# A change to a kernel

A Trainium2 kernel in raw Bass. Each change is traced through the code before it is run; then its result is given, and at the end why.

## The inputs

From the reference program:

~~~python
D_MODEL = 1024
BATCH = 1
SEQ = 2048
DEPTH = 1
CHUNK = 64
Q_BLOCK = 128
EPS = 1e-6
NEG_INF = -1e30
ATT_HEADS = 8
ATT_KV_HEADS = 2
ATT_HEAD_DIM = 64
ATT_Q_WIDTH = ATT_HEADS * ATT_HEAD_DIM
ATT_KV_WIDTH = ATT_KV_HEADS * ATT_HEAD_DIM
IDX_HEADS = 8
IDX_DIM = 32
TOPK_MAX = 256
ROPE_THETA = 500000.0
ROPE_FRACTION = 4
MLSTM_HEADS = 4
MLSTM_HEAD_DIM = 128
MLSTM_WIDTH = MLSTM_HEADS * MLSTM_HEAD_DIM
CONV_WIDTH = 4
N_GROUPS = 4
EXPERTS_PER_GROUP = 8
N_EXPERTS = N_GROUPS * EXPERTS_PER_GROUP
TOP_K_EXPERTS = 2
D_EXPERT = 512
MOE_BLOCK = 128
SPLIT_SIZES = (ATT_Q_WIDTH, ATT_KV_WIDTH, ATT_KV_WIDTH,
               IDX_HEADS * IDX_DIM, IDX_DIM, IDX_HEADS,
               MLSTM_WIDTH, MLSTM_WIDTH, MLSTM_WIDTH, MLSTM_WIDTH,
               MLSTM_HEADS, MLSTM_HEADS,
               D_MODEL, D_MODEL)
D_IN_PROJ = sum(SPLIT_SIZES)
kernel_name = 'hybrid_dsa_mlstm_hmoe_block'
~~~

The reference program's inputs, by name, type and shape:

~~~text
x: float32 [1, 2048, 1024]
positions: int32 [1, 2048]
g_norm_mix: float32 [1, 1024]
w_in: float32 [1, 1024, 5168]
g_q_att: float32 [1, 64]
g_k_att: float32 [1, 64]
w_conv_mlstm: float32 [1, 4, 1024]
b_conv_mlstm: float32 [1, 1024]
b_igate: float32 [1, 4]
b_fgate: float32 [1, 4]
g_norm_mlstm_out: float32 [1, 512]
w_proj_att: float32 [1, 512, 1024]
w_proj_mlstm: float32 [1, 512, 1024]
w_out: float32 [1, 1024, 1024]
g_norm_moe: float32 [1, 1024]
w_router_group: float32 [1, 1024, 4]
b_router_group: float32 [1, 4]
w_router_expert: float32 [1, 1024, 32]
b_router_expert: float32 [1, 32]
w_exp_gate: float32 [1, 32, 1024, 512]
w_exp_up: float32 [1, 32, 1024, 512]
w_exp_down: float32 [1, 32, 512, 1024]
~~~

## The kernel

This version passes the check below. Parts that the changes do not touch are left out, as marked.

~~~python
from contextlib import ExitStack
import concourse.bass as bass
from concourse import mybir
import numpy as np
F32 = mybir.dt.float32
F32R = mybir.dt.float32r
BF16 = mybir.dt.bfloat16
I32 = mybir.dt.int32
U32 = mybir.dt.uint32
ALU = mybir.AluOpType
ACT = mybir.ActivationFunctionType
AX = mybir.AxisListType
P = 128
SEQ, DM = 2048, 1024
NT = SEQ // P
KT = DM // P
NCH = SEQ // 512
# ... lines 18 to 20 left out
AH, AKV, AD = 8, 2, 64
IH, ID = 8, 32
TOPK = 256
CONV = 4
MH, MD = 4, 128
NG, EG, DE = 4, 8, 512
# ... lines 27 to 42 left out
        self.eng, self.sem, self.done, self.at, self.k = eng, sem, 0, 0, 0
# ... lines 44 to 48 left out
        self.at, self.k = at, 0
    def end(self, trips, per):
        assert self.k == per, (self.k, per)
        self.done, self.at, self.k = self.done + trips * per, 0, 0
class Prog:
# ... lines 54 to 69 left out
        def sem(name):
            held.append(nc.alloc_semaphore(prefix + name))
            if name in first:
                nc.gpsimd.sem_inc(held[-1], START)
            return held[-1]
        c.callback(release)
        return sem
    def dram(self, name, shape, dt=F32):
        kw = {} if self.kind == "Internal" else {"kind": self.kind}
        self.d[name] = self.nc.dram_tensor(name, shape, dt, **kw).ap()
        return self.d[name]
# ... lines 81 to 88 left out
    return [float(np.float32(np.float64(ROPE_THETA) ** (-2.0 * j / 16))) for j in range(8)]
# ... lines 90 to 100 stand in the diff
        o = sb("out", [P, 2, HS])
        ps = c.enter_context(nc.psum_tensor("b_ps", [P, 2, 2, HS], F32))
        y_in = [sem(f"y{k}") for k in range(4)]
# ... lines 104 to 109 stand in the diff
        block = c.enter_context(nc.Block())
        def tiles(eng, weights, rest):
            weights(0, 0, 0)
            with eng.Fori(0, KT // 2) as t:
# ... lines 114 to 116 left out
                    weights(2 * t + 2, 0, t + 1)
# ... lines 118 to 128 stand in the diff
                for k, name in ((0, "w_proj_att"), (1, "w_proj_mlstm")):
# ... lines 130 to 132 left out
            def gates(m, b, t):
                for s in range(2):
                    sp.wait_ge(o_ok, 2 * m + (s + 1))
                    for k in range(2):
                        sp.dma_start(gt[:, s, k, :], pg.d["projT"][bass.ds(C_GA + k * DM + m * P, P), s * HS:(s + 1) * HS]
                                     ).then_inc(g_in[s], 16)
# ... lines 139 to 146 stand in the diff
                act.wait_ge(mm, 4 * t + (2 * b + 1))
                nc.scalar.copy(w_hi[:, b, :, :], raw[:, b, :, :]).then_inc(wh_ok, 1)
            def gates(m, b, t):
                for s in range(2):
                    act.wait_ge(g_in[s], 32 * m + 32)
                    nc.scalar.activation(gt[:, s, :, :], gt[:, s, :, :], ACT.Sigmoid).then_inc(sg_ok, 1)
            tiles(act, weights, gates)
        @block.vector
# ... lines 155 to 162 stand in the diff
                nc.vector.tensor_tensor(w_lo[:, b, :, :], raw[:, b, :, :], w_hi[:, b, :, :].bitcast(F32), ALU.subtract).then_inc(wl_ok, 1)
# ... lines 164 to 173 left out
        def _(pe):
            pe.sem_inc(mm, FREE_MM)
            pe.wait_ge(y_l, 8)
            with pe.Fori(0, KT // 2) as t:
                for b in range(2):
                    m = 2 * t + b
                    pe.wait_ge(wl_ok, m + 1 + START)
                    for s in range(2):
                        pe.wait_ge(a_ok, 2 * m + (s + 1))
                        for br in range(2):
                            for k in range(4 * br, 4 * br + 4):
                                for r, (w, y) in enumerate(((w_hi, y_hi), (w_hi, y_lo), (w_lo, y_hi))):
                                    for q in range(2):
                                        at = s * HS + q * 512
# ... lines 188 to 198 left out
def output_and_router(pg):
# ... lines 200 to 203 left out
    with ExitStack() as c:
        sb = lambda n, s, d=F32: c.enter_context(nc.sbuf_tensor("o_" + n, s, d))
        sem = pg.semaphores(c, "o_", "lg_ok lg_ps ml xn_ok xt_ok")
# ... lines 207 to 210 left out
        X, XN, XT, SQ = sb("x", [P, 2, DM]), sb("xn", [P, 2, DM]), sb("xT", [P, 2, KT, P]), sb("sq", [P, DM])
        G = sb("gain", [P, DM])
        WR = sb("wr", [P, KT, NR])
        LG = sb("lg", [P, NT, NR])
# ... lines 215 to 225 left out
        (consts, setup, wh, wl, mh, ml, mm, x1_ok, sq_ok, rt_ok, rs_ok, xn_ok, tr, xt_ok, lg_ps, lg_ok, lg_st) = (sem(n) for n in (
            "consts", "setup", "wh", "wl", "mh", "ml", "mm", "x1_ok", "sq_ok", "rt_ok", "rs_ok", "xn_ok", "tr", "xt_ok", "lg_ps", "lg_ok", "lg_st"))
# ... lines 228 to 368 left out
def route(pg):
# ... lines 370 to 375 left out
    with ExitStack() as c:
        sb = lambda n, s, d=F32: c.enter_context(nc.sbuf_tensor("r_" + n, s, d))
        sem = pg.semaphores(c, "r_")
        LG, BI = sb("lg", [P, NT, NR]), sb("bias", [P, 1, NR])
        gm, gs, ge = sb("gm", [P, NT, 1]), sb("gs", [P, NT, 1]), sb("ge", [P, NT, NG])
# ... lines 381 to 401 left out
        loads, setup, setup_d, own, ex_in, ex_ok, pe_in, pe_ok, out_ok, zst, st = (sem(n) for n in (
            "loads", "setup", "setup_d", "own", "ex_in", "ex_ok", "pe_in", "pe_ok", "out_ok", "zst", "st"))
# ... lines 404 to 523 left out
        sb = lambda n, s, d=F32: c.enter_context(nc.sbuf_tensor("e_" + n, s, d))
        sem = pg.semaphores(c, "e_", "y_ps ya_ok yv_ok")
# ... lines 526 to 532 left out
        Y = sb("y", [P, DM])
# ... lines 534 to 543 left out
        (be_in, setup, gh, gl, dh, dl, xt_ps, xh_ok, xl_ok, gu_ps, sg_ok, h_ok, ht_ps, hh_ok, hl_ok, y_ps, ya_ok, yv_ok) = (
            sem(n) for n in ("be_in", "setup", "gate_up_hi", "gate_up_lo", "down_hi", "down_lo", "xt_ps", "xh_ok", "xl_ok", "gu_ps", "sg_ok", "h_ok", "ht_ps",
                             "hh_ok", "hl_ok", "y_ps", "ya_ok", "yv_ok"))
        ix_ok = sem("ix_ok")
        ix_in, x_in, y_st = pg.sw_sem("e_ix_in"), pg.sw_sem("e_x_in"), pg.sw_sem("e_y_st", primed=True)
# ... lines 549 to 607 left out
            def store(n):
                pool.wait_ge(ya_ok, n + 1 + START)
                pool.wait_ge(yv_ok, n + 1 + START)
                pool.dma_start(yb_d[bass.ds(n * P, P), :], Y[:, :]).then_inc(y_st, 16)
# ... lines 612 to 763 left out
def combine(pg):
    nc = pg.nc
    with ExitStack() as c:
        sb = lambda n, s, d=F32: c.enter_context(nc.sbuf_tensor("c_" + n, s, d))
        sem = pg.semaphores(c, "c_")
        SL, GA = sb("sl", [P, 2, NT], I32), sb("ga", [P, 2, NT])
        X, Y = sb("x", [P, 4, DM]), sb("y", [P, 4, 2, DM])
        consts, a_ok, o_ok = sem("consts"), sem("a"), sem("o")
        x_in = [sem(f"x{b}") for b in range(4)]
        y_in = [pg.sw_sem(f"y_gathered{b}") for b in range(4)]
# ... lines 774 to 824 left out
ORDER = (6, 7, 8, 4, 0, 1, 2, 3, 5)
# ... lines 826 to 838 left out
        sem = pg.semaphores(c, from_start="p1_h p1_lo p1_rt p1_tr")
# ... lines 840 to 919 left out
    sb = lambda n, s, d=F32: c.enter_context(nc.sbuf_tensor("a_" + n, s, d))
    TAB, CE = sb("tables", [P, 4, SEQ]), sb("expanded", [P, 2, 4, P])
    X, T1, T2, SQ = sb("x", [P, 3, 512]), sb("t1", [P, 2, 512]), sb("t2", [P, 512]), sb("sq", [P, 3, 512])
    HI, LO = sb("hi", [P, 2, 512], F32R), sb("lo", [P, 2, 512], F32R)
    turn_a, turn_i, same = sb("turn_heads", [P, P]), sb("turn_index", [P, P]), sb("same_head", [P, P])
# ... lines 925 to 931 left out
    (loads, setup, sin_arg, sin_ok, ce_ok, wh_ok, wl_ok, unit_ok, x_ok, ev_ok, t1_ok, rot_ok, t2_ok, aux_ps, aux_ok, y_ok, hi_ok, lo_ok, own_v, own_p) = (
        sem("a_" + n) for n in ("loads", "setup", "sin_arg", "sin_ok", "expanded_ok", "w_hi_ok", "w_lo_ok", "unit_ok", "x_ok", "unit_out_ok", "t1_ok",
                                "rot_ok", "t2_ok", "aux_ps", "aux_ok", "y_ok", "hi_ok", "lo_ok", "own_v", "own_p"))
# ... lines 935 to 947 left out
        def load(m):
            sp.wait_ge(wl_ok, m)
            sp.dma_start(w_raw[:, :, :], w_v[:, :, ORDER[m] * P:(ORDER[m] + 1) * P]).then_inc(w_in, 16)
        def store(u):
            tile, q = ORDER[u // NCH], u % NCH
            if u >= ROPED:
                sp.wait_ge(aux_ok, u + 9)
                sp.dma_start(pg.d["v"][:, 4 * q:4 * q + 4, :, :], T1[:, u % 2, :].rearrange("p (t v d) -> p t v d", v=AKV, d=AD)).then_inc(v_st[u % 2], 16)
                return
            sp.wait_ge(hi_ok, u + 1)
            sp.wait_ge(lo_ok, u + 1)
            for s, part in enumerate((HI, LO)):
                if u < IDX:
                    out = pg.d["iq_parts"][s, (tile - 6) * P:(tile - 5) * P, cols(q)]
                elif u < KEY:
                    out = pg.d["ik_parts"][s, :, cols(q)]
                elif tile == 4:
                    out = pg.d["k_parts"][s, :, cols(q)]
                else:
                    out = pg.d["q_parts"][s, tile * P:(tile + 1) * P, cols(q)]
                rows = ID if IDX <= u < KEY else P
                sp.dma_start(out, part[0:rows, u % 2, :].bitcast(F32)).then_inc(hl_st[u % 2], 16)
# ... lines 970 to 993 left out
        own = Steps(pool, own_p)
# ... lines 995 to 1128 left out
        own = Steps(dve, own_v)
# ... lines 1130 to 1180 left out
        for part, turn in ((KH, TURN1), (KL, TURN1), (KH, TURN2), (KL, TURN2), (K, TURN3)):
# ... lines 1182 to 1203 left out
SCORE_STEPS = [(n, h, lo, hi) for quad in QUADS for _, n in quad for h in range(IH) for lo, hi in pieces(n)]
# ... lines 1205 to 1231 left out
def tail_and_index(pg, h_hi, h_lo):
# ... lines 1233 to 1235 left out
    with ExitStack() as c:
        sb = lambda n, s, d=F32: c.enter_context(nc.sbuf_tensor("x_" + n, s, d))
        sem = pg.semaphores(c, "x_")
# ... lines 1239 to 1242 left out
        S, R, G = sb("score", [P, 4, SEQ]), sb("relu", [P, 2, 1024]), sb("above", [P, SEQ], BF16)
# ... lines 1244 to 1249 left out
        w_in, loads, setup, iw_ok = (sem(n) for n in ("w_in", "loads", "setup", "iw_ok"))
# ... lines 1251 to 1254 left out
        z_ok, relu_ok, sum_ok, sg_ok, flip_ok, cand_ok, act_cnt, t_ok, back_ok, m_ok, mb_ok, own_s = (sem(n) for n in (
            "z_ok", "relu_ok", "sum_ok", "sign_ok", "flip_ok", "cand_ok", "act_cnt", "t_ok", "back_ok", "m_ok", "mb_ok", "own"))
# ... lines 1257 to 1260 left out
        MB = [S[:, j, 0:SEQ // 2].bitcast(BF16) for j in range(4)]
# ... lines 1262 to 1268 left out
            def load(m):
                at, w = cols(m)
                if m:
                    sp.wait_ge(wl_ok, m)
                sp.dma_start(w_raw[:, :, 0:w], w_v[:, :, at:at + w]).then_inc(w_in, 16)
            def store(u):
                at, w = cols(u // NCH)
                sp.wait_ge(ev_ok, u + 1)
                sp.dma_start(proj[at:at + w, (u % NCH) * 512:(u % NCH + 1) * 512], out_t[0:w, u % 2, :]).then_inc(stored[u % 2], 16)
# ... lines 1278 to 1293 left out
            def load(x):
                if x >= 2:
                    pool.wait_ge(z_ok, sum(IH * len(pieces(n)) for n in BLOCKS[:x - 1]))
                src = pg.d["iq_parts"].rearrange("s (h d) n -> s d h n", d=ID)
                for k in range(4):
                    pool.dma_start(IQ[k * ID:(k + 1) * ID, x % 2, :, :].bitcast(F32), src[k // 2, :, :, BLOCKS[x] * P:(BLOCKS[x] + 1) * P]
                                   ).then_inc(iq_in[x % 2], 16)
            def store(x, j):
                n = BLOCKS[x]
                pool.wait_ge(mb_ok, x + 1)
                pool.dma_start(mask_d[n][:, 0:width(n)], MB[j][:, 0:width(n)]).then_inc(mask_st[j], 16)
# ... lines 1305 to 1324 left out
        def _(pe):
# ... lines 1326 to 1345 left out
            def z(k):
                n, h, lo, hi = SCORE_STEPS[k]
# ... lines 1348 to 1379 left out
        def _(act):
# ... lines 1381 to 1387 left out
            def out(u):
                w = cols(u // NCH)[1]
                act.wait_ge(unit_ok, u + 1)
                if u >= 2:
                    act.wait_ge(stored[u % 2], 16 * (u // 2))
                nc.scalar.copy(out_t[0:w, u % 2, :], ps[0:w, u % 4, :]).then_inc(ev_ok, 1)
# ... lines 1394 to 1401 left out
            def relu(k):
                n, h, lo, hi = SCORE_STEPS[k]
# ... lines 1404 to 1561 left out
def attend_and_recur(pg):
# ... lines 1563 to 1568 stand in the diff
    R4, E1, HALO = AH // AKV, MD + 1, CONV - 1
    KS_SCALE = MD ** -0.5
    AHEAD, RING = 4, 6
    STEPS = [(n, v) for n in range(NT) for v in range(AKV)]
    FIRST = [sum(n + 1 for n, _ in STEPS[:s]) for s in range(len(STEPS) + 1)]
    FLAT = FIRST[-1]
    at_nm, at_st, at = {0: 0}, {}, 1
    for s, (n, v) in enumerate(STEPS):
        for j in range(n + 1):
            at_st[s, j], at = at, at + 1
            if j == 0 and s + 1 < len(STEPS):
                at_nm[s + 1], at = at, at + 1
    def parts(n):
        return [(a, min(width(n), a + 512)) for a in range(0, width(n), 512)]
# ... lines 1583 to 1610 stand in the diff
        bi, bf, one = (sb("g_" + n, [RW, 1]) for n in ("bi", "bf", "one"))
        ends, car, gx, gdec = sb("g_ends", [RW, 2]), sb("g_car", [RW, 2]), sb("g_x", [RW, 1]), sb("g_dec", [RW, 1])
        E4, C4, C2 = sb("g_E4", [MH, NT, 2]), sb("g_C4", [MH, NT + 1]), sb("g_C2", [MH, NT, 2])
        COL = sb("g_cols", [P, 4, MH, NT])
        U, CY, TH = sb("v_U", [P, 3, HALO + 512]), sb("v_Y", [P, 3, 512]), sb("v_T", [P, 2, 512])
        wt, bt = sb("v_w", [P, CONV, 2 * MH]), sb("v_b", [P, 2 * MH])
        X, MN, WI = sb("m_X", [P, 2, 4, MH, P]), sb("m_MN", [P, 2, MH, P]), sb("m_WI", [P, 2, MH, P])
        DEC, CAUS = sb("m_DEC", [P, MH, NT]), sb("m_caus", [P, P])
        QW, AR, MP, KW, T1, T2, SQ = (sb("m_" + n, [P, MH, P]) for n in ("QW", "AR", "PT", "KW", "T1", "T2", "SQ"))
# ... lines 1620 to 1622 left out
# ... lines 1623 to 1634 stand in the diff
        c_in, pad, y0_ok, tap_ok, th_ok, cy_ok = (sem("u_" + n) for n in ("in", "pad", "y0_ok", "tap_ok", "th_ok", "out_ok"))
# ... lines 1636 to 1646 left out
        def _(sp):
            def load(n):
                src = pg.d["q_parts"].rearrange("s (h d) n -> s d h n", d=AD)[:, :, :, n * P:(n + 1) * P]
                for k in range(2):
                    sp.dma_start(Q[k * AD:(k + 1) * AD, n % 4, :, :].bitcast(F32), src[0]).then_inc(q_in[n % 4], 16)
                sp.dma_start(Q2[0:AD, n % 4, :, :].bitcast(F32), src[1]).then_inc(q_in[n % 4], 16)
                if n >= 2:
                    sp.dma_start(MB[:, n % 4, 0:width(n)], pg.d["mask"][n][:, 0:width(n)]).then_inc(mk_in[n % 4], 16)
            def load_unit(j):
# ... lines 1656 to 1658 left out
                lo = max(0, q * 512 - HALO)
# ... lines 1660 to 1665 left out
            def load_chunk(k):
                b, at = k % 2, slice(k * P, (k + 1) * P)
# ... lines 1668 to 1671 left out
                for z in range(2):
                    sp.dma_start(X[:, b, z, :, :], qk_d[z * MH:(z + 1) * MH, :, at].rearrange("h p n -> p h n")).then_inc(x_in[b], 16)
                for z, row in ((2, C_MV), (3, C_MO)):
# ... lines 1675 to 1710 stand in the diff
                    sp.dma_start(wi_d, gW[:, 1, :]).then_inc(g_dma, 16)
                    sp.dma_start(dec_d.rearrange("o r -> r o"), gdec[:, :]).then_inc(g_dma, 16)
                    sp.wait_ge(g_dma, 112)
                    sp.dma_start(DEC[:, :, :].rearrange("p h c -> p (h c)"), dec_d[0].partition_broadcast(P)).then_inc(m_in, 16)
                j = unit_at(f, 4)
                if j is not None:
                    store_unit(j)
                    if j + 3 < len(UNITS_AT):
                        load_unit(j + 3)
# ... lines 1720 to 1744 stand in the diff
            g = nc.gpsimd
            own = Steps(pool, setup)
            identity(nc, pool, idb[:, :], idb_ok)
# ... lines 1748 to 1754 left out
            for n in range(2):
                own(g.memset(MB[:, n, 0:width(n)], 0.0))
                own(g.memset(MB[0:AD, n, width(n) - AD:width(n)], NEG))
# ... lines 1758 to 1766 stand in the diff
                    pool.wait_ge(st_ok, at_nm[s - RING] + 1)
                for h in range(R4):
                    last = g.tensor_scalar(D[:, s % RING, h, :], idf[:, :], nmx[:, s % RING, h:h + 1], None, ALU.mult)
                last.then_inc(d_ok, 1)
            def side(f):
                k = chunk_at(f, -4)
                if k is not None:
                    pool.wait_ge(x_in[k % 2], 96 * (k // 2 + 1))
                    if k:
                        pool.wait_ge(n_ps, k)
                    g.tensor_tensor(QW[:, :, :], X[:, k % 2, 0], WI[:, k % 2], ALU.mult).then_inc(qw_ok, 1)
                k = chunk_at(f, 7)
                if k is not None:
                    pool.wait_ge(n_ps, k + 1)
                    if k:
                        pool.wait_ge(cn_ok, k)
                    else:
                        pool.wait_ge(m_in, 32)
                    g.tensor_tensor(CN[:, :, :], CN[:, :, :], DEC[:, :, k:k + 1].broadcast_to([P, MH, E1]), ALU.mult).then_inc(cs_ok, 1)
                k = chunk_at(f, 11)
                if k is not None:
                    pool.wait_ge(t1_ok, k + 1)
                    if k:
                        pool.wait_ge(yt_ps, k)
                    g.tensor_tensor(T2[:, :, :], T1[:, :, :], GN[:, :, :], ALU.mult).then_inc(h_ok, 1)
# ... lines 1792 to 1797 stand in the diff
# ... lines 1798 to 1809 left out
        def _(pe):
            made = 0
            def logits(s, x):
                n, v = STEPS[s]
# ... lines 1814 to 1822 stand in the diff
                if u >= 2:
                    pe.wait_ge(p_ok, u - 1)
                nc.tensor.matmul(ST[:, u % 2, :], ROW[:, :], D[:, s % RING, :, :].rearrange("p h n -> p (h n)"),
                                 start=True, stop=True).then_inc(st_ok, 1)
            def logits_t(s, j):
                n, v = STEPS[s]
                u = at_st[s, j]
                if j == 0:
                    pe.wait_ge(p_ok, at_nm[s] + 1)
                    if v == 0:
                        if n >= 2:
                            pe.wait_ge(mk_in[n % 4], mask_loads(n))
# ... lines 1835 to 1853 stand in the diff
                        last = nc.tensor.transpose(B2[:, 0, z * RW:(z + 1) * RW], gW[:, z, :], idf[0:RW, 0:RW])
                    last.then_inc(g_tr, 1)
                k = chunk_at(f, 0)
# ... lines 1857 to 1887 left out
                k = chunk_at(f, 9)
                if k is not None:
                    pe.wait_ge(n1_ok, k + 1)
# ... lines 1891 to 1911 stand in the diff
                x = 0
                for j in range(n + 1):
# ... lines 1914 to 1919 left out
                    while x < due(s, j):
                        logits(s + AHEAD, x)
                        made, x = made + 1, x + 1
# ... lines 1923 to 1927 left out
        def _(act):
            a = nc.scalar
            def shift_row(s):
                n, v = STEPS[s]
                act.wait_ge(st_ok, at_nm[s] + 1)
# ... lines 1933 to 1939 stand in the diff
                    a.activation(gdec[:, :], gdec[:, :], ACT.Exp).then_inc(g_ex, 1)
# ... lines 1941 to 1946 stand in the diff
                    a.activation(CY[:, b, :], U[:, b, 0:512], ACT.Identity, scale=wt[:, 0, m:m + 1], bias=bt[:, m:m + 1]).then_inc(y0_ok, 1)
                j = unit_at(f, 1)
                if j is not None:
# ... lines 1950 to 1967 left out
                if k is not None:
# ... lines 1969 to 1971 left out
                    a.copy(hv(N1[:, :, :]), wide).then_inc(n1_ok, 1)
# ... lines 1973 to 1985 stand in the diff
                    u, f = at_st[s, j], FIRST[s] + j
                    act.wait_ge(st_ok, u + 1)
                    if f >= 3:
                        act.wait_ge(pv_ok, f - 2)
# ... lines 1990 to 1996 stand in the diff
        def _(dve):
            v_ = nc.vector
            own = Steps(dve, own_s)
            seen = 0
            def maximum(s, x, seen):
                n, v = STEPS[s]
                if v == 0 and x == 0:
                    if n >= 2:
                        dve.wait_ge(mk_in[n % 4], mask_loads(n))
                    else:
                        dve.wait_ge(mk_set, 1)
# ... lines 2008 to 2039 stand in the diff
                    v_.tensor_tensor(gdec[:, :], gx[:, :], car[:, 0:1], ALU.add)
                    v_.tensor_scalar(gW[:, 3, :], gd[:, :], gx[:, :], None, ALU.add)
                    v_.tensor_scalar(gW[:, 1, :], gM[:, :], -1.0, car[:, 0:1], ALU.mult, ALU.add)
                    own(v_.tensor_tensor(gW[:, 2, :], gb[:, :], gM[:, :], ALU.add))
# ... lines 2044 to 2050 stand in the diff
                    own(v_.tensor_scalar(GN[:, :, :], GN[:, :, :], 0.5, None, ALU.mult))
                j = unit_at(f, 0)
                if j is not None:
# ... lines 2054 to 2077 left out
                if k is not None:
# ... lines 2079 to 2083 left out
                                            op0=ALU.mult, op1=ALU.mult).then_inc(mp_ok, 1)
# ... lines 2085 to 2091 stand in the diff
                    v_.tensor_reduce(ss[:, :], SQ[:, :, :], AX.X, ALU.add)
                    own(v_.reciprocal(rec[:, :], den[:, :]))
                    own(v_.tensor_tensor(ms[:, :], ss[:, :], rec[:, :], ALU.mult))
                    own(v_.tensor_tensor(ms[:, :], ms[:, :], rec[:, :], ALU.mult))
# ... lines 2096 to 2101 stand in the diff
                        own(v_.scalar_tensor_tensor(out=rs[:, :], in0=nw[:, :], scalar=1.5, in1=rs[:, :], op0=ALU.add, op1=ALU.mult))
# ... lines 2103 to 2106 left out
                k = chunk_at(f, 10)
                if k is not None:
# ... lines 2109 to 2115 stand in the diff
                    if k >= 2:
# ... lines 2117 to 2137 stand in the diff
                    seen += 1
                negated(s, seen)
            for s, (n, v) in enumerate(STEPS):
                x = 0
                for j in range(n + 1):
# ... lines 2143 to 2154 stand in the diff
    pg = Prog(nc, ins)
    pg.out = out
# ... lines 2157 to 2175 left out
~~~

## The check

Each version is built for the chip and then run in the instruction-level simulator with its race detector on. The run must end, and the outputs must be finite and agree with the reference within bounds. A version can fail by a data race, a semaphore race, a deadlock, NaN or inf, wrong values, a read of memory that it has not written, or a refusal by the build. The simulator fills memory that was never written with NaN and refuses most reads of bytes that still belong to an earlier tile. The race detector takes semaphore waits and drains, with what follows from them, as order. Queue order serves between TensorE's matmuls and transposes, except in the row-tile case below; on another engine it does not order a compute instruction's write after an earlier compute instruction's read, whatever the distance. It also counts as data races, when nothing orders them, two engines on one PSUM bank and 32-partition quadrant, reads included; two matmuls from different row tiles of one tiling mode into one bank and quadrant; and two Pool instructions in which different Q7 cores both read or both write the same 16 partitions, the cores being counted from each operand's start partition. A wait on an engine's compute instruction covers its earlier compute instructions. Most reads of SBUF or PSUM bytes last written under another tensor's name are refused, padding included.

## Change 1, to the kernel above

~~~diff
--- before.py
+++ after.py
@@ -90,11 +90,14 @@
 def merge_branches(pg):
     nc, i = pg.nc, pg.i
     m_d = pg.dram("mergedT", (KT, P, SEQ))
+    rec_d = pg.dram("inverse_sums", (AH, SEQ))
     HS = SEQ // 2
+    ORDER = [4, 5, 6, 7, 0, 1, 2, 3]
     with ExitStack() as c:
         sb = lambda n, s, d=F32: c.enter_context(nc.sbuf_tensor("b_" + n, s, d))
         sem = pg.semaphores(c, "b_", "wl")
         y_hi, y_lo = sb("y_hi", [P, 8, SEQ], F32R), sb("y_lo", [P, 8, SEQ], F32R)
+        SUM, REC = sb("sums", [P, AH * SEQ // P]), sb("inverse", [P, 4, SEQ])
         raw = sb("raw", [P, 2, 8, P])
         w_hi, w_lo = sb("w_hi", [P, 2, 8, P], F32R), sb("w_lo", [P, 2, 8, P], F32R)
         gt = sb("gate", [P, 2, 2, HS])
@@ -104,6 +107,7 @@
         w_in = [sem(f"w{b}") for b in range(2)]
         g_in = [sem(f"g{b}") for b in range(2)]
         st = [pg.sw_sem(f"merge_stored{b}", primed=True) for b in range(2)]
+        sum_in, rec_ok, rec_st, rec_in, n_ok = (sem(n) for n in ("sum_in", "rec_ok", "rec_st", "rec_in", "normed"))
         y_h, y_l, wh_ok, wl_ok, mm, sg_ok, a_ok, o_ok = (sem(n) for n in ("yh", "yl", "wh", "wl", "mm", "sg", "a", "o"))
         yr = gt[:, :, :, :].rearrange("p a b n -> p (a b n)").rearrange("p (k n) -> p k n", n=SEQ)
         FREE, FREE_MM = 2, 3
@@ -118,11 +122,18 @@
                 rest(2 * t + 1, 1, t)
         @block.sync
         def _(sp):
-            for k in range(8):
-                if k >= 2:
-                    sp.wait_ge(y_l, k - 1)
+            sp.dma_start(SUM[:, :], pg.d["exp_sums"].rearrange("h (a b) -> (h a) b", b=AH * SEQ // P)).then_inc(sum_in, 16)
+            for at, k in enumerate(ORDER):
+                if at >= 2:
+                    sp.wait_ge(y_l, at - 1)
                 src = pg.d["y_attT" if k < 4 else "y_mlT"]
                 sp.dma_start(yr[:, k % 2, :], src[:, k % 4, :]).then_inc(y_in[k % 4], 16)
+                if at == 1:
+                    sp.wait_ge(rec_ok, 1)
+                    sp.dma_start(rec_d.rearrange("h (a b) -> (h a) b", b=AH * SEQ // P), SUM[:, :]).then_inc(rec_st, 16)
+                    sp.wait_ge(rec_st, 16)
+                    for z in range(2):
+                        sp.dma_start(REC[z * AD:(z + 1) * AD, :, :], rec_d[z::2, :].partition_broadcast(AD)).then_inc(rec_in, 16)
             sp.wait_ge(y_l, 8)
             def weights(m, b, t):
                 sp.wait_ge(wl_ok, 2 * t + START)
@@ -139,8 +150,11 @@
             tiles(sp, weights, gates)
         @block.scalar
         def _(act):
-            for k in range(8):
-                act.wait_ge(y_in[k % 4], 16 * (k // 4 + 1))
+            for k in ORDER:
+                if k < 4:
+                    act.wait_ge(n_ok, k + 1)
+                else:
+                    act.wait_ge(y_in[k % 4], 16)
                 nc.scalar.copy(y_hi[:, k, :], yr[:, k % 2, :]).then_inc(y_h, 1)
             def weights(m, b, t):
                 act.wait_ge(w_in[b], 32 * t + 32)
@@ -155,8 +169,14 @@
         def _(dve):
             dve.sem_inc(o_ok, FREE)
             dve.sem_inc(a_ok, FREE)
-            for k in range(8):
-                dve.wait_ge(y_h, k + 1)
+            dve.wait_ge(sum_in, 16)
+            nc.vector.reciprocal(SUM[:, :], SUM[:, :]).then_inc(rec_ok, 1)
+            for at, k in enumerate(ORDER):
+                if k < 4:
+                    dve.wait_ge(y_in[k], 32)
+                    dve.wait_ge(rec_in, 32)
+                    nc.vector.tensor_tensor(yr[:, k % 2, :], yr[:, k % 2, :], REC[:, k, :], ALU.mult).then_inc(n_ok, 1)
+                dve.wait_ge(y_h, at + 1)
                 nc.vector.tensor_tensor(y_lo[:, k, :], yr[:, k % 2, :], y_hi[:, k, :].bitcast(F32), ALU.subtract).then_inc(y_l, 1)
             def weights(m, b, t):
                 dve.wait_ge(wh_ok, m + 1)
@@ -1563,6 +1583,7 @@
     nc, i = pg.nc, pg.i
     y_d, ym_d = pg.dram("y_attT", (P, AH // 2, SEQ)), pg.dram("y_mlT", (P, MH, SEQ))
     qk_d = pg.dram("qkT", (2 * MH, P, SEQ))
+    sum_d = pg.dram("exp_sums", (AH, SEQ))
     RW = MH * NT
     m_d, wi_d, dec_d = pg.dram("m_neg_rows", (RW, P)), pg.dram("inter_rows", (RW, P)), pg.dram("decay_rows", (1, RW))
     end_d, car_d = pg.dram("chunk_ends", (RW, 2)), pg.dram("chunk_carry", (RW, 2))
@@ -1583,28 +1604,30 @@
     LOG = [R4 * len(parts(n)) for n, _ in STEPS]
     def due(s, j):
         return LOG[s + AHEAD] * (j + 1) // (STEPS[s][0] + 1) if s + AHEAD < len(STEPS) else 0
-    CHUNK0, PERIOD = 30, 15
-    UNITS_AT = [1 + 2 * m if q == 0 else CHUNK0 + 4 * PERIOD * (q - 1) - 11 + 7 * m for q in range(4) for m in range(2 * MH)]
+    CHUNK0, PERIOD, NKC = 32, 15, 4
+    UNITS_AT = [1 + 5 * m // 2 if q == 0 else CHUNK0 + 4 * PERIOD * (q - 1) - 11 + 7 * m for q in range(4) for m in range(2 * MH)]
     def chunk_at(f, off):
         c, r = divmod(f - CHUNK0 - off, PERIOD)
         return c if r == 0 and 0 <= c < NT else None
     def unit_at(f, off):
         return UNITS_AT.index(f - off) if f - off in UNITS_AT else None
+    def ended(f, off):
+        return FIRST.index(f - off) - 1 if f - off in FIRST[1:] else None
     with ExitStack() as c:
         sb = lambda n, s, d=F32: c.enter_context(nc.sbuf_tensor("t_" + n, s, d))
         sem = pg.semaphores(c, "t_")
         KS, K2 = sb("k", [P, AKV, SEQ], F32R), sb("k_shift", [P, AKV, SEQ], F32R)
-        V = sb("v", [P, NT, AKV, P])
+        V = sb("v", [P, NT, AKV, AD + 1])
         Q, Q2 = sb("q", [P, 4, AH, P], F32R), sb("q_shift", [P, 4, AH, P], F32R)
         MB = sb("mask", [P, 4, SEQ], BF16)
         D, ROW = sb("diag_max", [P, RING, R4, P], F32R), sb("to_row", [P, P], F32R)
         idf, idb = sb("ident", [P, P]), sb("ident_b", [P, P], BF16)
-        junk = sb("junk", [P, 2, 512], BF16)
+        junk = sb("junk", [P, 3, 512], BF16)
         mxp, nmx = sb("max_part", [P, 2, R4, 4]), sb("neg_max", [P, RING, R4])
-        PT, RS, Y = sb("probT", [P, 3, 512]), sb("inv_sum", [AD, AKV, 512]), sb("y", [P, 2, AH // 2, P])
-        L = c.enter_context(nc.psum_tensor("t_L", [P, 2, 512], F32))
+        PT, OU = sb("probT", [P, 3, 512]), sb("out", [AD + 1, 3, R4, P])
+        L = c.enter_context(nc.psum_tensor("t_L", [P, 3, 512], F32))
         ST = c.enter_context(nc.psum_tensor("t_ST", [P, 2, 512], F32))
-        O = c.enter_context(nc.psum_tensor("t_O", [P, AKV, 512], F32))
+        O = c.enter_context(nc.psum_tensor("t_O", [P, R4, P], F32))
         B2 = c.enter_context(nc.psum_tensor("t_B2", [P, 2, 512], F32))
         gF, gI, ge, gl, gb, gd, gc, gM = (sb("g_" + n, [RW, P]) for n in ("F", "I", "e", "l", "b", "d", "cm", "M"))
         gW = sb("g_W", [RW, 4, P])
@@ -1623,12 +1646,14 @@
         magic = sb("m_magic", [P, MH], I32)
         hv = lambda z: z.rearrange("p (a b) n -> p a b n", b=2)
         wide = B2[:, :, :].rearrange("p a (b n) -> p a b n", b=2)[:, :, :, 0:E1]
-        k_in, v_in, setup, idf_ok, idb_ok, row_ok = (sem(n) for n in ("k_in", "v_in", "setup", "idf_ok", "idb_ok", "row_ok"))
+        setup, idf_ok, idb_ok, row_ok = (sem(n) for n in ("setup", "idf_ok", "idb_ok", "row_ok"))
+        k_in = [sem(f"k_in{q}") for q in range(NKC)]
+        v_in = [sem(f"v_in{q}") for q in range(NKC)]
         q_in = [sem(f"q_in{b}") for b in range(4)]
         mk_in = [sem(f"mask_in{b}") for b in range(4)]
-        y_st = [sem(f"y_stored{b}") for b in range(2)]
-        mk_set, l_ok, mx_ok, nm_ok, d_ok, st_ok, p_ok, pv_ok, rs_ok, y_ok = (sem(n) for n in (
-            "mask_set", "l_ok", "mx_ok", "nm_ok", "d_ok", "st_ok", "p_ok", "pv_ok", "rs_ok", "y_ok"))
+        y_st = [sem(f"y_stored{b}") for b in range(3)]
+        mk_set, l_ok, mx_ok, nm_ok, d_ok, st_ok, p_ok, pv_ok, ou_ok = (sem(n) for n in (
+            "mask_set", "l_ok", "mx_ok", "nm_ok", "d_ok", "st_ok", "p_ok", "pv_ok", "out_ok"))
         g_in, g_w, g_ex, g_tr, g_ev, g_dma, own_s = (sem("g_" + n) for n in ("in", "w", "ex", "tr", "ev", "dma", "own"))
         u_in = [sem(f"u_in{b}") for b in range(3)]
         c_st = [sem(f"u_stored{b}") for b in range(3)]
@@ -1675,36 +1700,43 @@
                     sp.dma_start(X[:, b, z, :, :], pg.d["projT"][row:row + MH * MD, at].rearrange("(h p) n -> p h n", p=P)).then_inc(x_in[b], 16)
                 for to, rows in ((MN, m_d), (WI, wi_d)):
                     sp.dma_start(to[:, b, :, :], rows.rearrange("(h c) n -> c h n", c=NT)[k].partition_broadcast(P)).then_inc(x_in[b], 16)
+            def load_keys(q):
+                part = slice(q * 512, (q + 1) * 512)
+                keys = pg.d["k_parts"].rearrange("s (v d) n -> s d v n", d=AD)[:, :, :, part]
+                for k in range(2):
+                    sp.dma_start(KS[k * AD:(k + 1) * AD, :, part].bitcast(F32), keys[k]).then_inc(k_in[q], 16)
+                sp.dma_start(K2[0:AD, :, part].bitcast(F32), keys[0]).then_inc(k_in[q], 16)
+                sp.dma_start(V[:, 4 * q:4 * q + 4, :, 0:AD], pg.d["v"][:, 4 * q:4 * q + 4]).then_inc(v_in[q], 16)
             rows = lambda at: pg.d["projT"][at:at + MH, :].rearrange("h (c n) -> (h c) n", n=P)
+            load(0)
+            load_keys(0)
+            load(1)
             sp.dma_start(gI[:, :], rows(C_IF)).then_inc(g_in, 16)
             sp.dma_start(gF[:, :], rows(C_IF + MH)).then_inc(g_in, 16)
             sp.dma_start(bi[:, :], i["b_igate"]).then_inc(g_in, 16)
             sp.dma_start(bf[:, :], i["b_fgate"]).then_inc(g_in, 16)
-            load(0)
-            keys = pg.d["k_parts"].rearrange("s (v d) n -> s d v n", d=AD)
-            for k in range(2):
-                sp.dma_start(KS[k * AD:(k + 1) * AD, :, :].bitcast(F32), keys[k]).then_inc(k_in, 16)
-            load(1)
-            sp.dma_start(K2[0:AD, :, :].bitcast(F32), keys[0]).then_inc(k_in, 16)
-            sp.dma_start(V[:, :, :, 0:AD], pg.d["v"]).then_inc(v_in, 16)
-            load(2)
             sp.dma_start(wt[:, :, :], i["w_conv_mlstm"]).then_inc(c_in, 16)
             sp.dma_start(bt[:, :], i["b_conv_mlstm"]).then_inc(c_in, 16)
+            load(2)
             for j in range(3):
                 load_unit(j)
             load(3)
+            load_keys(1)
             sp.dma_start(GN[:, :, :].rearrange("p h n -> p (h n)"), i["g_norm_mlstm_out"].partition_broadcast(P)).then_inc(m_in, 16)
-            sp.wait_ge(g_w, 1)
-            sp.dma_start(end_d, ends[:, :]).then_inc(g_dma, 16)
-            sp.wait_ge(g_dma, 16)
-            sp.dma_start(E4[:, :, :], end_d.rearrange("(h c) k -> h c k", c=NT)).then_inc(g_dma, 16)
             def side(f):
-                if f == 3:
+                if f in (3, 7):
+                    load_keys(2 + f // 7)
+                if f == 4:
+                    sp.wait_ge(g_w, 1)
+                    sp.dma_start(end_d, ends[:, :]).then_inc(g_dma, 16)
+                    sp.wait_ge(g_dma, 16)
+                    sp.dma_start(E4[:, :, :], end_d.rearrange("(h c) k -> h c k", c=NT)).then_inc(g_dma, 16)
+                if f == 7:
                     sp.wait_ge(g_w, 2)
                     sp.dma_start(car_d.rearrange("(h c) k -> h c k", c=NT), C2[:, :, :]).then_inc(g_dma, 16)
                     sp.wait_ge(g_dma, 48)
                     sp.dma_start(car[:, :], car_d).then_inc(g_dma, 16)
-                if f == 10:
+                if f == 14:
                     sp.wait_ge(g_w, 3)
                     sp.wait_ge(g_ex, 6)
                     sp.dma_start(m_d, gM[:, :]).then_inc(g_dma, 16)
@@ -1720,25 +1752,29 @@
                 k = chunk_at(f, -9)
                 if k is not None:
                     load_chunk(k)
-                k = chunk_at(f, 14)
+                k = chunk_at(f, 15)
                 if k is not None:
                     sp.wait_ge(ym_ok, k + 1)
                     sp.dma_start(ym_d[:, :, k * P:(k + 1) * P], YM[:, k % 2, :, :]).then_inc(ym_st[k % 2], 16)
-            def store(n):
-                sp.wait_ge(y_ok, 2 * n + 2)
-                sp.dma_start(y_d[:, :, n * P:(n + 1) * P], Y[:, n % 2, :, :]).then_inc(y_st[n % 2], 16)
-            for s, (n, v) in enumerate(STEPS):
-                for j in range(n + 1):
-                    if j == 0 and v == 0 and n >= 1:
-                        store(n - 1)
-                        if n + 3 < NT:
-                            load(n + 3)
-                    side(FIRST[s] + j)
-            for f in range(FLAT, FLAT + 20):
+            def store(s):
+                n, v = STEPS[s]
+                sp.wait_ge(ou_ok, s + 1)
+                for k in range(2):
+                    sp.dma_start(y_d[k * AD:(k + 1) * AD, 2 * v:2 * v + 2, n * P:(n + 1) * P],
+                                 OU[0:AD, s % 3, k::2, :]).then_inc(y_st[s % 3], 16)
+                sp.dma_start(sum_d[v * R4:(v + 1) * R4, n * P:(n + 1) * P].rearrange("(o h) n -> o h n", o=1), OU[AD:AD + 1, s % 3, :, :]
+                             ).then_inc(y_st[s % 3], 16)
+            for f in range(FLAT + 20):
+                s = ended(f, 1)
+                if s is not None:
+                    store(s)
+                    n, v = STEPS[s]
+                    if v == 1 and n + 4 < NT:
+                        load(n + 4)
                 side(f)
-            store(NT - 1)
+            for b in range(3):
+                sp.wait_ge(y_st[b], 48 * len(range(b, len(STEPS), 3)))
             for b in range(2):
-                sp.wait_ge(y_st[b], 16 * (NT // 2))
                 sp.wait_ge(ym_st[b], 16 * (NT // 2))
         @block.gpsimd
         def _(pool):
@@ -1758,9 +1794,8 @@
             pool.sem_inc(mk_set, 1)
             own(g.memset(ROW[:, :].bitcast(F32), 0.0))
             own(g.memset(ROW[:, AD:AD + 1].bitcast(F32), 1.0))
-            own(g.memset(K2[AD:P, :, :].bitcast(F32), 0.0))
-            own(g.memset(K2[AD:AD + 1, :, :].bitcast(F32), 1.0))
-            g.memset(V[:, :, :, AD:P], 1.0).then_inc(row_ok, 1)
+            own(g.memset(K2[AD:AD + 1, :, 0:512].bitcast(F32), 1.0))
+            g.memset(V[:, :, :, AD:AD + 1], 1.0).then_inc(row_ok, 1)
             def diagonal(s):
                 pool.wait_ge(nm_ok, s + 1)
                 if s >= RING:
@@ -1792,6 +1827,9 @@
             pool.wait_ge(row_ok, 1)
             for s in range(AHEAD):
                 diagonal(s)
+            pool.wait_ge(d_ok, AHEAD)
+            g.memset(K2[AD:AD + 1, :, 512:SEQ].bitcast(F32), 1.0).then_inc(row_ok, 1)
+            pool.wait_ge(row_ok, 2)
             own(g.memset(CAUS[:, :], 0.0))
             own(g.affine_select(out=CAUS[:, :], in_=CAUS[:, :], compare_op=ALU.is_ge, fill=NEG, base=0,
                                 pattern=[[1, P]], channel_multiplier=-1))
@@ -1814,9 +1852,11 @@
                 h, (lo, hi) = v * R4 + x // len(parts(n)), parts(n)[x % len(parts(n))]
                 if x == 0 and v == 0:
                     pe.wait_ge(q_in[n % 4], 48 * (n // 4 + 1))
-                if made >= 2:
-                    pe.wait_ge(mx_ok, made - 1)
-                nc.tensor.matmul(L[:, made % 2, 0:hi - lo], Q[:, n % 4, h, :], KS[:, v, lo:hi], start=True, stop=True).then_inc(l_ok, 1)
+                if n == lo // P and v == 0:
+                    pe.wait_ge(k_in[lo // 512], 48)
+                if made >= 3:
+                    pe.wait_ge(mx_ok, made - 2)
+                nc.tensor.matmul(L[:, made % 3, 0:hi - lo], Q[:, n % 4, h, :], KS[:, v, lo:hi], start=True, stop=True).then_inc(l_ok, 1)
             def shift_row(s):
                 u = at_nm[s]
                 pe.wait_ge(d_ok, s + 1)
@@ -1835,19 +1875,23 @@
                         else:
                             pe.wait_ge(mk_set, 1)
                 pe.wait_ge(p_ok, u - 1)
+                if n == j and j % 4 == 0 and v == 0:
+                    pe.wait_ge(v_in[j // 4], 16)
+                    if j == 4:
+                        pe.wait_ge(row_ok, 2)
                 o = ST[:, u % 2, :]
                 keys = slice(j * P, (j + 1) * P)
                 nc.tensor.matmul(o, KS[:, v, keys], Q[:, n % 4, v * R4:(v + 1) * R4, :], start=True, stop=False)
                 nc.tensor.matmul(o, MB[:, n % 4, keys], idb[:, :].unsqueeze(1).broadcast_to([P, R4, P]), start=False, stop=False)
-                nc.tensor.matmul(o, K2[:, v, keys], Q2[:, n % 4, v * R4:(v + 1) * R4, :], start=False, stop=True).then_inc(st_ok, 1)
+                nc.tensor.matmul(o, K2[0:AD + 1, v, keys], Q2[0:AD + 1, n % 4, v * R4:(v + 1) * R4, :], start=False, stop=True).then_inc(st_ok, 1)
             def values(s, j):
                 n, v = STEPS[s]
                 pe.wait_ge(p_ok, at_st[s, j] + 1)
-                if j == 0 and s >= 2:
-                    pe.wait_ge(y_ok, s - 1)
-                nc.tensor.matmul(O[:, v, :], V[:, j, v, :], PT[:, (FIRST[s] + j) % 3, :], start=(j == 0), stop=(j == n)).then_inc(pv_ok, 1)
+                if j == 0 and s:
+                    pe.wait_ge(ou_ok, s)
+                nc.tensor.matmul(O[0:AD + 1, :, :], V[:, j, v, :], PT[:, (FIRST[s] + j) % 3, :], start=(j == 0), stop=(j == n)).then_inc(pv_ok, 1)
             def side(f):
-                if f == 8:
+                if f == 12:
                     pe.wait_ge(g_w, 3)
                     pe.wait_ge(g_ex, 6)
                     for z in range(4):
@@ -1891,21 +1935,19 @@
                     for h in range(MH):
                         last = nc.tensor.matmul(wide[:, h // 2, h % 2, :], KW[:, h, :], VO[:, h, :], start=True, stop=True)
                     last.then_inc(u_ps, 1)
-                k = chunk_at(f, 12)
+                k = chunk_at(f, 13)
                 if k is not None:
                     pe.wait_ge(cn_ok, k + 1)
                     pe.wait_ge(h_ok, k + 1)
                     for h in range(MH):
                         last = nc.tensor.transpose(B2[:, 0, h * P:(h + 1) * P], T2[:, h, :], idf[:, :])
                     last.then_inc(yt_ps, 1)
-            pe.wait_ge(k_in, 48)
             for s in range(AHEAD):
                 for x in range(LOG[s]):
                     logits(s, x)
                     made += 1
             pe.wait_ge(row_ok, 1)
             pe.wait_ge(idb_ok, 2)
-            pe.wait_ge(v_in, 16)
             shift_row(0)
             before = None
             for s, (n, v) in enumerate(STEPS):
@@ -1933,7 +1975,13 @@
                 a.copy(Q2[AD:P, n % 4, v * R4:(v + 1) * R4, :],
                        ST[AD:P, at_nm[s] % 2, :].rearrange("p (h n) -> p h n", n=P)).then_inc(p_ok, 1)
             def side(f):
-                if f == 7:
+                if f == 1:
+                    act.wait_ge(setup, 1)
+                    act.wait_ge(own_s, 2)
+                    a.activation(ge[:, :], gl[:, :], ACT.Exp, scale=-1.0).then_inc(g_ex, 1)
+                    act.wait_ge(g_ex, 1)
+                    a.activation(gl[:, :], ge[:, :], ACT.Ln, bias=one[:, :]).then_inc(g_ex, 1)
+                if f == 11:
                     act.wait_ge(g_w, 3)
                     for z in range(1, 4):
                         a.activation(gW[:, z, :], gW[:, z, :], ACT.Exp).then_inc(g_ex, 1)
@@ -1941,6 +1989,9 @@
                 j = unit_at(f, 0)
                 if j is not None:
                     m, b = j % (2 * MH), j % 3
+                    if j == 0:
+                        act.wait_ge(pad, 1)
+                        act.wait_ge(c_in, 33)
                     act.wait_ge(u_in[b], 16 * (j // 3 + 1))
                     if j >= 3:
                         act.wait_ge(c_st[b], 16 * (j // 3))
@@ -1973,13 +2024,11 @@
                     act.wait_ge(n1_ok, k + 1)
                     a.activation(den[:, :], N1[:, :, MD], ACT.Abs).then_inc(sq_ok, 1)
                     a.activation(SQ[:, :, :], N1[:, :, 0:MD], ACT.Square).then_inc(sq_ok, 1)
-            act.wait_ge(setup, 1)
-            act.wait_ge(own_s, 2)
-            a.activation(ge[:, :], gl[:, :], ACT.Exp, scale=-1.0).then_inc(g_ex, 1)
-            act.wait_ge(g_ex, 1)
-            a.activation(gl[:, :], ge[:, :], ACT.Ln, bias=one[:, :]).then_inc(g_ex, 1)
-            act.wait_ge(pad, 1)
-            act.wait_ge(c_in, 33)
+            def out(s):
+                act.wait_ge(pv_ok, FIRST[s + 1])
+                if s >= 3:
+                    act.wait_ge(y_st[s % 3], 48 * (s // 3))
+                a.copy(OU[:, s % 3, :, :], O[0:AD + 1, :, :]).then_inc(ou_ok, 1)
             shift_row(0)
             for s, (n, v) in enumerate(STEPS):
                 for j in range(n + 1):
@@ -1990,7 +2039,10 @@
                     a.activation(PT[:, f % 3, :], ST[:, u % 2, :], ACT.Exp).then_inc(p_ok, 1)
                     if j == 0 and s + 1 < len(STEPS):
                         shift_row(s + 1)
+                    if j == 0 and s:
+                        out(s - 1)
                     side(f)
+            out(len(STEPS) - 1)
             for f in range(FLAT, FLAT + 20):
                 side(f)
         @block.vector
@@ -2008,32 +2060,37 @@
                 h, p = divmod(x, len(parts(n)))
                 lo, hi = parts(n)[p]
                 dve.wait_ge(l_ok, seen + 1)
-                if seen >= 2:
-                    dve.wait_ge(mx_ok, seen - 1)
-                v_.tensor_tensor_reduce(junk[:, seen % 2, 0:hi - lo], L[:, seen % 2, 0:hi - lo], MB[:, n % 4, lo:hi], 1.0, -3e38,
+                if seen >= 3:
+                    dve.wait_ge(mx_ok, seen - 2)
+                v_.tensor_tensor_reduce(junk[:, seen % 3, 0:hi - lo], L[:, seen % 3, 0:hi - lo], MB[:, n % 4, lo:hi], 1.0, -3e38,
                                         ALU.add, ALU.max, mxp[:, s % 2, h, p:p + 1]).then_inc(mx_ok, 1)
             def negated(s, seen):
                 dve.wait_ge(mx_ok, seen)
                 v_.tensor_reduce(nmx[:, s % RING, :], mxp[:, s % 2, :, 0:len(parts(STEPS[s][0]))], AX.X, ALU.max, negate=True).then_inc(nm_ok, 1)
-            def outputs(s):
-                n, v = STEPS[s]
-                dve.wait_ge(pv_ok, FIRST[s + 1])
-                v_.reciprocal(RS[:, v, :], O[AD:P, v, :]).then_inc(rs_ok, 1)
-                dve.wait_ge(rs_ok, s + 1)
-                if n >= 2 and v == 0:
-                    dve.wait_ge(y_st[n % 2], 16 * (n // 2))
-                rv = RS[:, v, :].rearrange("p (m s n) -> p m s n", s=2, n=P)
-                ov = O[0:AD, v, :].rearrange("p (m s n) -> p m s n", s=2, n=P)
-                for k in range(2):
-                    last = v_.tensor_tensor(Y[k * AD:(k + 1) * AD, n % 2, 2 * v:2 * v + 2, :], ov[:, :, k, :], rv[:, :, k, :], ALU.mult)
-                last.then_inc(y_ok, 1)
             def side(f):
+                if f == 0:
+                    dve.wait_ge(g_in, 64)
+                    own(v_.tensor_scalar(gF[:, :], gF[:, :], bf[:, :], None, ALU.add))
+                    own(v_.scalar_tensor_tensor(out=gl[:, :], in0=gF[:, :], scalar=-1.0, in1=gF[:, :], op0=ALU.mult, op1=ALU.max))
+                    v_.tensor_scalar(gF[:, :], gF[:, :], 0.0, None, ALU.min)
+                    own(v_.tensor_scalar(gI[:, :], gI[:, :], bi[:, :], None, ALU.add))
+                    dve.wait_ge(c_in, 32)
+                    v_.tensor_scalar(wt[:, :, :], wt[:, :, :], 0.5, None, ALU.mult)
+                    v_.tensor_scalar(bt[:, :], bt[:, :], 0.5, None, ALU.mult).then_inc(c_in, 1)
                 if f == 2:
+                    dve.wait_ge(g_ex, 2)
+                    own(v_.tensor_tensor(gF[:, :], gF[:, :], gl[:, :], ALU.subtract))
+                    own(v_.tensor_tensor_scan(gb[:, :], gF[:, :], gF[:, :], 0.0, ALU.add, ALU.bypass))
+                    own(v_.tensor_tensor(gd[:, :], gI[:, :], gb[:, :], ALU.subtract))
+                    own(v_.tensor_tensor_scan(gc[:, :], gd[:, :], gd[:, :], -3e38, ALU.max, ALU.bypass))
+                    v_.tensor_copy(ends[:, 0:1], gb[:, P - 1:P])
+                    v_.tensor_tensor(ends[:, 1:2], gb[:, P - 1:P], gc[:, P - 1:P], ALU.add).then_inc(g_w, 1)
+                if f == 6:
                     dve.wait_ge(g_dma, 32)
                     own(v_.tensor_tensor_scan(C4[:, 1:NT + 1], E4[:, :, 0], E4[:, :, 1], 0.0, ALU.add, ALU.max))
                     v_.tensor_copy(C2[:, :, 0], C4[:, 0:NT])
                     v_.tensor_copy(C2[:, :, 1], C4[:, 1:NT + 1]).then_inc(g_w, 1)
-                if f == 6:
+                if f == 10:
                     dve.wait_ge(g_dma, 64)
                     own(v_.tensor_scalar(gM[:, :], gc[:, :], car[:, 0:1], None, ALU.max))
                     own(v_.tensor_tensor(gx[:, :], ends[:, 0:1], car[:, 1:2], ALU.subtract))
@@ -2044,7 +2101,7 @@
                     v_.tensor_scalar(gW[:, 2, :], gW[:, 2, :], -1.0, None, ALU.mult)
                     v_.tensor_copy(gW[:, 0, :], gd[:, :])
                     v_.tensor_scalar(gM[:, :], gM[:, :], -1.0, None, ALU.mult).then_inc(g_w, 1)
-                if f == 9:
+                if f == 13:
                     dve.wait_ge(g_tr, 1)
                     v_.tensor_copy(COL[:, :, :, :].rearrange("p k h c -> p (k h c)"), B2[:, 0, 0:4 * RW]).then_inc(g_ev, 1)
                     dve.wait_ge(m_in, 16)
@@ -2085,7 +2142,7 @@
                     dve.wait_ge(s_ps, 2 * k + 2)
                     v_.scalar_tensor_tensor(out=KW[:, :, :], in0=B2[:, 1, :].rearrange("p (h n) -> p h n", n=P), scalar=KS_SCALE,
                                             in1=COL[:, 3, :, k:k + 1].broadcast_to([P, MH, P]), op0=ALU.mult, op1=ALU.mult).then_inc(kw_ok, 1)
-                k = chunk_at(f, 9)
+                k = chunk_at(f, 8)
                 if k is not None:
                     dve.wait_ge(sq_ok, 2 * k + 2)
                     own(v_.tensor_tensor(den[:, :], den[:, :], COL[:, 2, :, k], ALU.max))
@@ -2096,6 +2153,8 @@
                     own(v_.tensor_scalar(ms[:, :], ms[:, :], 1.0 / MD, EPS, ALU.mult, ALU.add))
                     own(v_.tensor_scalar(rs[:, :].bitcast(I32), ms[:, :].bitcast(I32), 1, None, ALU.logical_shift_right))
                     own(v_.tensor_tensor(rs[:, :].bitcast(I32), magic[:, :], rs[:, :].bitcast(I32), ALU.subtract))
+                k = chunk_at(f, 9)
+                if k is not None:
                     for _ in range(3):
                         own(v_.scalar_tensor_tensor(out=nw[:, :], in0=rs[:, :], scalar=-0.5, in1=rs[:, :], op0=ALU.mult, op1=ALU.mult))
                         own(v_.tensor_tensor(nw[:, :], nw[:, :], ms[:, :], ALU.mult))
@@ -2109,7 +2168,7 @@
                     dve.wait_ge(cs_ok, k + 1)
                     dve.wait_ge(u_ps, k + 1)
                     v_.tensor_tensor(hv(CN[:, :, :]), hv(CN[:, :, :]), wide, ALU.add).then_inc(cn_ok, 1)
-                k = chunk_at(f, 13)
+                k = chunk_at(f, 14)
                 if k is not None:
                     dve.wait_ge(yt_ps, k + 1)
                     dve.wait_ge(e_ok, 2 * k + 2)
@@ -2117,21 +2176,6 @@
                         dve.wait_ge(ym_st[k % 2], 16 * (k // 2))
                     v_.scalar_tensor_tensor(out=YM[:, k % 2, :, :], in0=X[:, k % 2, 3], scalar=1.0, in1=B2[:, 0, :].rearrange("p (h n) -> p h n", n=P),
                                             op0=ALU.add, op1=ALU.mult).then_inc(ym_ok, 1)
-            dve.wait_ge(g_in, 64)
-            own(v_.tensor_scalar(gF[:, :], gF[:, :], bf[:, :], None, ALU.add))
-            own(v_.scalar_tensor_tensor(out=gl[:, :], in0=gF[:, :], scalar=-1.0, in1=gF[:, :], op0=ALU.mult, op1=ALU.max))
-            v_.tensor_scalar(gF[:, :], gF[:, :], 0.0, None, ALU.min)
-            own(v_.tensor_scalar(gI[:, :], gI[:, :], bi[:, :], None, ALU.add))
-            dve.wait_ge(g_ex, 2)
-            own(v_.tensor_tensor(gF[:, :], gF[:, :], gl[:, :], ALU.subtract))
-            own(v_.tensor_tensor_scan(gb[:, :], gF[:, :], gF[:, :], 0.0, ALU.add, ALU.bypass))
-            own(v_.tensor_tensor(gd[:, :], gI[:, :], gb[:, :], ALU.subtract))
-            own(v_.tensor_tensor_scan(gc[:, :], gd[:, :], gd[:, :], -3e38, ALU.max, ALU.bypass))
-            v_.tensor_copy(ends[:, 0:1], gb[:, P - 1:P])
-            v_.tensor_tensor(ends[:, 1:2], gb[:, P - 1:P], gc[:, P - 1:P], ALU.add).then_inc(g_w, 1)
-            dve.wait_ge(c_in, 32)
-            v_.tensor_scalar(wt[:, :, :], wt[:, :, :], 0.5, None, ALU.mult)
-            v_.tensor_scalar(bt[:, :], bt[:, :], 0.5, None, ALU.mult).then_inc(c_in, 1)
             for s in range(AHEAD):
                 for x in range(LOG[s]):
                     maximum(s, x, seen)
@@ -2143,12 +2187,9 @@
                     while x < due(s, j):
                         maximum(s + AHEAD, x, seen)
                         seen, x = seen + 1, x + 1
-                    if j == 0 and s:
-                        outputs(s - 1)
                     if j == n and s + AHEAD < len(STEPS):
                         negated(s + AHEAD, seen)
                     side(FIRST[s] + j)
-            outputs(len(STEPS) - 1)
             for f in range(FLAT, FLAT + 20):
                 side(f)
 def build(nc, ins, out):
~~~

### Trace

1. Hunks in order.
   - merge: `rec_d`, `ORDER`, tiles `SUM` and `REC`, five semaphores.
   - merge sync: loads `exp_sums`, stores `rec_d`, broadcasts it to `REC`. Scalar and vector: new tile order, a multiply before the split.
   - attend setup: `sum_d`, `CHUNK0` 32, new `UNITS_AT`, `ended`, `V` 65 wide, `junk` and `L` with three slots, `OU` for `RS` and `Y`, one-bank `O`, four `k_in` and `v_in`, three `y_st`.
   - attend sync: `load_keys`, gate transfers moved to f=4, 7, 14, stores per step.
   - pool: `K2` row 64 set in two parts.
   - PE: key and value waits, K=65 and M=65 matmuls, `ou_ok`.
   - scalar: gate Exp/Ln at f=1, `out(s)`.
   - vector: `outputs` removed, gate work at f=0, 2, 6, 10, 13, chunk offsets 8/9/14.

2. PSUM in attend: `L` [P,3,512] takes 3 banks, `ST` 2, `O` [P,4,128] 1 and `B2` 2. That makes 8 of 8, and each matmul output is at most 2 KiB. It fits.

3. Does `L` with three slots stay ordered? PE at made=3 waits `mx_ok` 1, so read 0 of slot 0 is complete. At made=10 it waits 8, so index 7 is complete, and 10%3 = 7%3 = 1. `junk` uses the same arithmetic. `mxp[s % 2]` is rewritten after `negated(s+1)`, whose `mx_ok` wait covers `negated(s)`. Closed.

4. Keys: `if n == lo // P and v == 0` waits `k_in[0]` at n=0 and `k_in[1]` at n=4, the first block with a part at 512. `k_in[3]` is met at n=12. Each group has two KS copies and one K2 copy, 48. Values: `v_in[j // 4]` is met at n=j=0,4,8,12. `K2[0:AD + 1]` row 64 is written by Pool; columns from 512 wait `row_ok` 2 at j=4. `Q2` row 64 comes from the scalar copy into `Q2[AD:P]`. No row above 64 is read. All bytes have writers.

5. Do the Pool memsets conflict across cores? The late K2 memset starts at partition 64, while the diagonals start at 0. `pool.wait_ge(d_ok, AHEAD)` precedes it and `pool.wait_ge(row_ok, 2)` follows. The early one is wrapped in `own`. The printed waits order them.

6. `O` reuse: `values(s,0)` waits `ou_ok` s, raised by `out(s-1)`, which waits `pv_ok` FIRST[s]. At s=1, `out(0)` runs in step 1 after exp(1,0), and needs values(0,0), whose own wait is on step 0 alone. `OU` slot 0 at s=3 waits 48, the three transfers of `store(0)`; at the end y_st[0] needs 48*11, y_st[1] 48*11, y_st[2] 48*10, total 32 stores. No cycle is seen.

7. Sync order: f=2 stores step 0, f=3 stores step 1 and loads block 4 into slot 0. `ou_ok` 2 implies that all PE reads of block 0 ended. f=32·17/2=272=FLAT, so f=273 stores step 31, inside the range FLAT+20. The gate chain runs DVE 0, ACT 1, DVE 2, SP 4, DVE 6, SP 7, DVE 10, ACT 11, PE 12, DVE 13, SP 14. g_dma reads 16, 32, 48, 64 as waited. No backward wait.

8. Units of q=0 start at 1,3,6,8,11,13,16,18; the last stores at 22, before `load_chunk(0)` at 23. q=1 starts at 21 and stores its last at 74, before 83. Inner chunk waits on N1 and B2 are partly left out; the printed ones at offsets 13, 14, 15 are monotone.

9. merge order: `y_in[0]` gets 16 for k=4 and 32 for k=0. The k=0 load is issued after `y_l` 3, so the scalar wait on 16 was already passed. Slot k%2 equals at%2. The multiply waits `rec_in` 32 and `y_in` 32; the copy waits `n_ok` k+1; the subtract waits `y_h` at+1. `rec_d` is read after `rec_st` 16. Head 2c+z sits at half z of column c in both `y_d` and `REC`. Values and order hold.

10. Is there room for `REC` and `SUM`? All merge tiles are printed. Bytes per partition:
    - `y_hi` 8·2048·4 = 65536
    - `y_lo` 65536
    - `raw` 2·8·128·4 = 8192
    - `w_hi` 8192
    - `w_lo` 8192
    - `gt` 2·2·1024·4 = 16384
    - `out` 2·1024·4 = 8192

    The old total is 180224, which is 176 KiB. `REC` adds 4·2048·4 = 32768 and `SUM` adds (8·2048/128)·4 = 512. The new total is 213504 bytes.

11. The Trainium skill's SBUF page gives 224 KiB active less 16 KiB of descriptor scratch, about 208 KiB, or 212992 bytes. 213504 exceeds it by 512 bytes. Is anything aliased to save this? `yr` is a view of `gt` and is already counted once; `SUM` and `REC` are separate entries of the same `ExitStack`, live with all the others. Nothing printed frees a tile before `REC` is allocated. A smaller scratch, if set in the left-out build lines, would be the only relief, and it is not shown.

12. The attend pool moves the other way: `V` 16384 to 8320, `RS` and `Y` 8192 replaced by `OU` 6144, `junk` plus 1024. No overflow arises there from this change.

13. Weighing: waits, slots and indices close wherever they are printed. The merge allocation stands 512 bytes above the usable partition size, and that is met during the build, on every schedule. The forecast is that the build refuses the kernel for lack of SBUF space, with some doubt about the exact scratch size.

Verdict before the run: the build refuses it (chance of passing: 34 in 100).

### Result

The version passed the check. It also gave the right result on a Trainium2 chip.

## Why change 1 passed

A near version failed with a data race:

~~~text
RaceCondition: Serialization hazard (Pool instruction with Q7 core 0 writing SBUF partitions 64-79 then Pool instruction with Q7 core 4 writing SBUF partitions 64-79): the earlier instruction is Pool instruction #179 and engine Pool is only synchronized with Pool instructions through #178 when the current instruction issues; two Q7 cores both reading, or both writing, the same 16 SBUF partitions at the same time can corrupt data and hang the Pool engine (seen on trn2 hardware). Make the Pool engine wait for the earlier instruction's completion before it issues the current one.
Earlier instruction:
[cut]
~~~

From that version to this one:

~~~diff
--- before.py
+++ after.py
@@ -1795,5 +1795,5 @@
             own(g.memset(ROW[:, :].bitcast(F32), 0.0))
             own(g.memset(ROW[:, AD:AD + 1].bitcast(F32), 1.0))
-            g.memset(K2[AD:AD + 1, :, 0:512].bitcast(F32), 1.0)
+            own(g.memset(K2[AD:AD + 1, :, 0:512].bitcast(F32), 1.0))
             g.memset(V[:, :, :, AD:AD + 1], 1.0).then_inc(row_ok, 1)
             def diagonal(s):
@@ -1828,5 +1828,7 @@
             for s in range(AHEAD):
                 diagonal(s)
+            pool.wait_ge(d_ok, AHEAD)
             g.memset(K2[AD:AD + 1, :, 512:SEQ].bitcast(F32), 1.0).then_inc(row_ok, 1)
+            pool.wait_ge(row_ok, 2)
             own(g.memset(CAUS[:, :], 0.0))
             own(g.affine_select(out=CAUS[:, :], in_=CAUS[:, :], compare_op=ALU.is_ge, fill=NEG, base=0,
~~~

The easiest place to break is the Pool setup. `K2[AD:AD + 1, ...]` starts at partition 64, so Q7 core 0 writes there. `V[:, :, :, AD:AD + 1]`, the diagonals and `CAUS` start at partition 0, so core 4 serves partitions 64-79. The bytes differ, yet two cores write the same 16 partitions. The message states the rule that decides this; the Trainium skill's GPSIMD page adds that consecutive Pool instructions are no barrier between cores.

The near version issued the first `K2` memset bare, directly before the `V` memset. Its message, core 0 then core 4 with Pool synchronized through the instruction just before the earlier one, likely names that pair: the late `K2` memset follows diagonals on which Pool had not waited. Here `own(...)` around the first memset supplies the missing wait. Around the late one, `pool.wait_ge(d_ok, AHEAD)` orders the diagonals before it and `pool.wait_ge(row_ok, 2)` orders it before `CAUS`. The near version lacked both. No run with only one of the two places repaired is shown.

The merge tiles add up to 213504 bytes per partition, and the build accepted them. The kernel also gave the right result on the chip.

The trace in hindsight. Step 11 went wrong. It set 213504 bytes against "about 208 KiB, or 212992 bytes" and took the 512-byte excess as a refusal. The sum in step 10 recounts correctly. What failed was the limit: the SBUF page gives ≈208 KiB after a 16 KiB scratch, an approximate figure, and the accepted build disagrees with it as a hard bound for this kernel. No printed line fixes the scratch at 16 KiB; step 11 noted that, and step 13 kept some doubt about the scratch size but still forecast a refusal. The printed evidence supported only a doubt, since the active size is 224 KiB.

Step 5 reached the real hazard and quoted both late waits, but passed over the neighbour of the early memset, the `V` write from partition 0, in one clause, and did not name core 0 and core 4. The other steps' counts hold: 8 PSUM banks, 272 flat steps, and 11, 11 and 10 stores over the three slots. The passing version does not have the fault that step 11 claimed.

To carry over. When a Pool memset starts at partition 64, check for a completion wait or an explicit drain between it and each Pool instruction that writes those 16 partitions from another start, even on different tensors. Treat an SBUF total within a few hundred bytes of an approximate limit as undecided.
